# A change to a kernel

A Trainium2 kernel in raw Bass. Each change is traced through the code before it is run; then its result is given, and at the end why.

## The inputs

From the reference program:

~~~python
D_MODEL = 1024
BATCH = 1
SEQ = 256
DEPTH = 2
GRID_W = 64
CTX_LEN = 256
EPS = 1e-6
ROPE_BASE = 10000.0
F32 = jnp.float32
ML_HEADS = 4
ML_QK = 128
ML_V = 256
ML_CHUNK = 64
ML_QKW = ML_HEADS * ML_QK
ML_W = ML_HEADS * ML_V
SSD_HEADS = 16
SSD_P = 64
SSD_N = 64
SSD_GROUPS = 2
SSD_HPG = SSD_HEADS // SSD_GROUPS
SSD_CONV = 5
SSD_CHUNK = 64
SSD_W = SSD_HEADS * SSD_P
SSD_GN = SSD_GROUPS * SSD_N
SSD_XBC = SSD_W + 2 * SSD_GN
MLA_HEADS = 8
MLA_NOPE = 64
MLA_ROPE = 32
MLA_V = 64
MLA_Q_RANK = 384
MLA_KV_RANK = 256
MLA_SCALE = (MLA_NOPE + MLA_ROPE) ** -0.5
Q_BLOCK = 128
RW_HEADS = 16
RW_N = 64
RW_DECAY_RANK = 64
RW_A_RANK = 64
RW_GATE_RANK = 128
RW_W = RW_HEADS * RW_N
N_EXPERTS = 16
N_GROUPS = 4
EXPERTS_PER_GROUP = N_EXPERTS // N_GROUPS
TOP_K = 2
EXPERT_FF = 512
AB_SPLITS = (ML_QKW, ML_QKW, ML_W, ML_W, 2 * ML_HEADS, 2 * ML_HEADS, SSD_W, SSD_XBC, 2 * SSD_HEADS)
AB_IN = sum(AB_SPLITS)
AB_OUT = ML_W + SSD_W
MLA_IN = sum(MLA_SPLITS)
RW_IN = sum(RW_SPLITS)
~~~

The reference program's inputs, by name, type and shape:

~~~text
x: float32 [1, 256, 1024]
c: float32 [1, 1024]
ctx: float32 [1, 256, 1024]
c_ctx: float32 [1024]
w_mod: float32 [2, 1024, 6144]
b_mod: float32 [2, 6144]
norm_g: float32 [2, 4, 1024]
ab_w_in: float32 [1, 1024, 5424]
ab_w_out: float32 [1, 2048, 1024]
ml_i_bias: float32 [1, 2, 4]
ml_f_bias: float32 [1, 2, 4]
ml_norm: float32 [1, 1024]
ssd_conv_w: float32 [1, 5, 1280]
ssd_conv_b: float32 [1, 1280]
ssd_dt_bias: float32 [1, 2, 16]
ssd_a_log: float32 [1, 2, 16]
ssd_d: float32 [1, 16]
ssd_norm: float32 [1, 1024]
cd_w_in: float32 [1, 1024, 4128]
cd_w_out: float32 [1, 1536, 1024]
mla_qn: float32 [1, 384]
mla_w_uq: float32 [1, 384, 768]
mla_kvn: float32 [1, 256]
mla_w_ukv: float32 [1, 256, 1024]
rw_mu: float32 [1, 3456]
rw_w0: float32 [1, 2, 1024]
rw_w2: float32 [1, 2, 64, 1024]
rw_a0: float32 [1, 2, 1024]
rw_a2: float32 [1, 2, 64, 1024]
rw_g2: float32 [1, 128, 1024]
rw_kk: float32 [1, 1024]
rw_ka: float32 [1, 1024]
rw_rk: float32 [1, 16, 64]
rw_ln: float32 [1, 1024]
router_w: float32 [1024, 16]
router_bias: float32 [16]
exp_w_gate: float32 [2, 16, 1024, 512]
exp_w_up: float32 [2, 16, 1024, 512]
exp_w_down: float32 [2, 16, 512, 1024]
sh_w_gate: float32 [2, 1024, 512]
sh_w_up: float32 [2, 1024, 512]
sh_w_down: float32 [2, 512, 1024]
~~~

## The kernel

This version passes the check below. Parts that the changes do not touch are left out, as marked.

~~~python
from contextlib import ExitStack
import numpy as np
import concourse.bass as bass
from concourse import mybir
F32 = mybir.dt.float32
F32R = mybir.dt.float32r
ALU = mybir.AluOpType
ACT = mybir.ActivationFunctionType
AX = mybir.AxisListType
P = 128
D = 1024
KD = D // P
NC_, NL = 256, 256
T = NC_ + NL
# ... lines 15 to 43 left out
NVT = -(-NVEC // P)
# ... lines 45 to 48 left out
def constants():
# ... lines 50 to 57 left out
    same = (s // 16) == (t // 16)
# ... lines 59 to 69 left out
    one = np.ones((P, 2, 8, L), np.float32)
# ... lines 71 to 73 left out
    rows = NL // 64
    ang_row = np.repeat(np.arange(rows, dtype=np.float32), 64)
    ang_col = np.tile(np.arange(64, dtype=np.float32), rows)
# ... lines 77 to 81 left out
class Steps:
    def __init__(self, known):
        self.known, self.new, self.block = known, {}, 0
    def name(self, label):
        return label if label[0] == "let go" else (self.block, label)
# ... lines 87 to 99 left out
    def wait_ge(self, sem, value):
        if sem is not None and self.waited.get(id(sem), 0) < value:
            self.waited[id(sem)] = value
            self.e.wait_ge(sem, value)
def program(nc, A, out, known):
    steps = Steps(known)
    with ExitStack() as ctx:
# ... lines 107 to 157 left out
        banks = ctx.enter_context(nc.psum_tensor("banks", [P, 8, 512], F32))
        ps = [banks[:, i, :] for i in range(8)]
        def region(at, *shape, rows=P):
            n = int(np.prod(shape))
            assert at + n <= 35000
            return shaped(arena[0:rows, at:at + n], shape)
# ... lines 164 to 185 left out
        for i, (key, c_) in enumerate(widest):
# ... lines 187 to 206 left out
        for n_, c_ in (("rv", C_RV), ("r", C_R)):
# ... lines 208 to 220 left out
        def stream_weights(last):
            while issued[0] <= min(last + NSLOT, len(pieces) - 1):
                i = issued[0]
                if i >= NSLOT:
                    sp.wait_ge(*at(("let go", i - NSLOT)))
# ... lines 226 to 228 left out
        def let_go(key):
            return ("let go", piece_at[key])
# ... lines 231 to 273 left out
        def mms(o, pairs, first=True, last=True):
            for n, (a, b) in enumerate(pairs):
                m = nc.tensor.matmul(o, a, b, start=first and n == 0, stop=last and n == len(pairs) - 1)
# ... lines 277 to 281 left out
        def vadd(o, a, b):
            return nc.vector.tensor_tensor(o, a, b, ALU.add)
# ... lines 284 to 292 left out
        class Norm:
            def __init__(self, tag, n, cols, dim, at_, sums, spread, rooms=4):
# ... lines 295 to 297 left out
                self.sq = region(at_, rooms, T)
                self.root = region(at_ + rooms * T, P)[:, 0:cols // 4]
# ... lines 300 to 307 left out
            def sum_quarters(self, k, quarters=range(4), first=None, last=None):
# ... lines 309 to 311 left out
                for i, q in enumerate(quarters):
# ... lines 313 to 343 left out
        def load_all():
            xin = region(0, TT, D)
            rows = region(4096, NVT, P)
# ... lines 347 to 352 left out
            def issue_small():
# ... lines 354 to 359 left out
                for n_, k_ in VEC_PARTS:
# ... lines 361 to 365 left out
                    while at < k_:
                        r = (a0 + at) % P
                        m = min(k_ - at, P - r)
                        load(nc.scalar, rows[r:r + m, (a0 + at) // P, :], src[at:at + m, :])
# ... lines 370 to 375 left out
            def pe_():
# ... lines 377 to 387 left out
                for t in range(NVT):
                    n = min(P, NVEC - t * P)
                    nc.tensor.transpose(ps[(4, 6, 7)[t]][:, 0:n], rows[0:n, t, :], ident[0:n, 0:n]).then_inc(pe_done, pe.tick(("vecT", t)))
# ... lines 391 to 438 left out
        def add_bias(l, r0, r1, dst, o):
            b0 = VEC["b_mod"] + 48 * l
            bias = vec[:, b0 + r0:b0 + r1].unsqueeze(2).to_broadcast([P, r1 - r0, 2])
            dve.step(vadd(dst, o[:, 2 * r0:2 * r1].rearrange("p (m s) -> p m s", s=2), bias))
# ... lines 443 to 449 left out
        def modulation():
            rows = region(30000, 4, 512)
            def pe_():
                row_sums(0, 0, ps[1])
                norm_u.spread_out()
                for m in range(1, 5):
                    if m < 4:
                        row_sums(0, m, ps[1 + m])
                    turn_row(0, m - 1, rows[:, m - 1], ps[0])
            def shift_job(j):
                return (j // 2, j % 2, slice(256 * (j % 2), 256 * (j % 2) + 256))
            def act_():
                norm_u.take_root()
                for m in range(4):
                    copy_row(0, m, ps[1 + m], rows[:, m])
# ... lines 465 to 530 left out
        def residual_modulated(r, v, y, a, shift, dst, c0=0, beside=None, sp_=None):
# ... lines 532 to 547 left out
            def dve_():
                r.invert()
                r.spread_landed(dve)
                for k in range(KD):
# ... lines 552 to 555 left out
                    vadd(h[:, k, c0:T], h[:, k, c0:T], y[:, k, c0:T]).then_inc(dve_done, dve.tick(("h", k)))
# ... lines 557 to 570 left out
        a_gates = region(30816, 3, T, rows=32)
        a_zero_row = region(1024, D)
        a_cb = region(9216, 2, 4, T)
        a_rows = region(30816, 7, T, rows=32)
# ... lines 575 to 617 left out
        def project_gates():
            def pe_():
                w, w_dt = weights("gates"), weights(("x", 2))
                for k in range(KD):
                    for rows, x in ((slice(0, 8), w[:, k, 0:8]), (slice(32, 40), w[:, k, 8:16]), (slice(64, 96), w_dt[:, k, 256:288])):
                        m = nc.tensor.matmul(ps[0][rows, :], x, a_u_plain[:, k, :], start=k == 0, stop=k == KD - 1)
                    m.then_inc(pe_done, pe.tick(("u used", k), *((("pg", 0), let_go("gates")) if k == KD - 1 else ())))
                for j in range(N_GATE_JOBS):
# ... lines 626 to 636 left out
                    else:
                        pe.wait_ge(*at(("w low", j)))
                        pairs = []
                        for k in range(KD):
                            pairs += three(high[:, k, :], low[:, k, :], u_high[:, k, :], u_low[:, k, :])
                        m = mms(o, pairs)
# ... lines 643 to 671 left out
            def sp_():
                load(nc.sync, a_mask, A["maskneg"])
                for i, (n_, m) in enumerate((("ml_i_bias", 8), ("ml_f_bias", 8), ("ssd_dt_bias", 32), ("ssd_a_log", 32))):
                    load(nc.sync, a_bias[0:m, i:i + 1], A[n_].rearrange("l a (h o) -> (l a h) o", o=1))
                with nc.allow_non_contiguous_dma(reason="a few words"):
                    for hf in range(2):
                        load(nc.sync, a_cols[64 * hf:64 * hf + 64, 16:24],
                             A["ssd_d"][0:1, hf::2].to_broadcast([64, 8]))
# ... lines 680 to 684 left out
        def soft(x, tmp, out, sign, tag):
# ... lines 686 to 695 left out
            dve.step(vadd(tmp[3], tmp[3], tmp[0]))
# ... lines 697 to 703 left out
        def scans(src, dst_f, dst_b, op, first):
# ... lines 705 to 708 left out
            dve.step(nc.vector.tensor_tensor_scan(dst_b[:, 0:NC_][:, ::-1], unit.to_broadcast([n, NC_]),
                                                  src[1][:, 0:NC_][:, ::-1], first, *how))
            dve.step(nc.vector.tensor_tensor_scan(dst_b[:, NC_:T][:, ::-1], unit.to_broadcast([n, NL]),
                                                  src[1][:, NC_:T][:, ::-1], dst_b[:, 0:1], *how))
# ... lines 713 to 719 left out
        def project_rest():
# ... lines 721 to 726 left out
            def mlstm_rows():
# ... lines 728 to 734 left out
                dve.step(vsub(gb, x, bb), "g rows")
                mf, mb = a_negm[:, 0], a_negm[:, 1]
                scans((gf, gb), mf, mb, ALU.max, 0.0)
                for b, m, e in ((bf, mf, 0), (bb, mb, 1)):
                    dve.step(vadd(tmp[0], b, m))
                    dve.step(nc.vector.tensor_scalar(a_em[:, e], tmp[0], -87.0, None, ALU.max), ("m", e))
                dve.step(nc.vector.tensor_scalar(a_negm, a_negm, -1.0, None, ALU.mult))
            def ssd_rows():
# ... lines 743 to 747 left out
                dve.step(nc.vector.tensor_copy(dt_rows, dt), "B rows")
# ... lines 749 to 771 left out
            def turn_rows():
                pe.wait_ge(*at("g rows"))
                pe.wait_ge(*at("B rows"))
                pe.wait_ge(*at("em rows"))
                for d, g in enumerate((gf, gb)):
# ... lines 777 to 780 left out
                for i, r in enumerate((a_brow[:, 0], a_brow[:, 1], dt_rows)):
# ... lines 782 to 786 left out
            def pe_():
                for j, (key, f) in enumerate(jobs):
# ... lines 789 to 791 left out
                    if key[0] == "v":
                        for tt in range(TT):
# ... lines 794 to 796 left out
                            c, pairs = slice(tt * P, tt * P + P), []
                            for k in range(2):
                                pairs += three(u_high[:, 2 * f + k, c], u_low[:, 2 * f + k, c], high[:, k, :], low[:, k, :])
                            m = mms(ps[t % 5], pairs, f == 0, f == 3)
# ... lines 801 to 804 left out
                    else:
                        if j >= 5:
                            pe.wait_ge(*at(("pr", "read", j - 5)))
                        pairs = []
                        for k in range(KD):
                            pairs += three(high[:, k, :], low[:, k, :], u_high[:, k, :], u_low[:, k, :])
                        mms(ps[j % 5], pairs).then_inc(pe_done, pe.tick(("pr", j), ("used", J)))
# ... lines 812 to 821 left out
            def act_():
# ... lines 823 to 839 left out
                for j, (key, f) in enumerate(jobs):
                    if j == 4:
                        for e in range(2):
                            act.wait_ge(*at(("m", e)))
                            nc.scalar.activation(a_em[:, e], a_em[:, e], ACT.Exp, scale=-1.0).then_inc(act_done, act.tick("em rows"))
# ... lines 845 to 884 left out
        def mlstm():
# ... lines 886 to 888 left out
            def head(it):
                return divmod(it, 2)
# ... lines 891 to 896 left out
            def token_tile(it, t):
                hd, _ = head(it)
                return a_h[:, t, hd * MLV:(hd + 1) * MLV]
            def pe_():
# ... lines 901 to 908 left out
                def exponents(it):
                    hd, d = head(it)
# ... lines 911 to 918 left out
                for it in range(n):
                    hd, d = head(it)
# ... lines 921 to 924 left out
                    for i, t in enumerate(tile_order[d]):
                        pe.wait_ge(*at(("tile out", 4 * it + i - 3)))
                        of = sources(d, t)
                        for k, s in enumerate(of):
# ... lines 929 to 932 left out
            def act_():
                def exponentials_row(it, i):
                    hd, d = head(it)
# ... lines 936 to 941 left out
                for it in range(n):
                    hd, d = head(it)
                    for i, t in enumerate(tile_order[d]):
                        if it + 1 < n:
                            exponentials_row(it + 1, i)
                        at_ = 4 * it + i
                        if d == 0:
                            act.wait_ge(*at(("inv", at_)))
                            nc.scalar.activation(token_tile(it, t), tile_bank(it, i)[:, 0:MLV], ACT.Copy, scale=head_inv[:, at_:at_ + 1]).then_inc(
                                act_done, act.tick(("tile out", at_)))
                        else:
                            act.wait_ge(*at(("tile out", at_)))
                            act.wait_ge(*at(("head square", TT * hd + i - 2)))
                            nc.scalar.activation(scratch[:, 256 * (i % 2):256 * (i % 2) + MLV], token_tile(it, t), ACT.Square,
                                                 accum_out=head_sums[:, TT * hd + t:TT * hd + t + 1]).then_inc(
                                act_done, act.tick(("head square", TT * hd + i)))
            def dve_():
                def mask(it):
# ... lines 960 to 962 left out
                    vadd(ps[4], ps[3], a_mask[:, it % 2]).then_inc(dve_done, dve.tick(("masked", it)))
                def weights_row(it, i):
                    hd, d = head(it)
# ... lines 966 to 971 left out
                def finish_tile(it, i):
                    hd, d = head(it)
                    t, at_ = tile_order[d][i], 4 * it + i
                    dve.wait_ge(*at(("num", it, i)))
                    inv, den = head_inv[:, at_:at_ + 1], tile_bank(it, i)[:, MLV:MLV + 1]
                    dve.step(nc.vector.tensor_tensor(inv, c_em[:, d, t, d * MLH + hd:d * MLH + hd + 1], den, ALU.max))
                    dve.step(nc.vector.scalar_tensor_tensor(inv, den, -1.0, inv, ALU.mult, ALU.max))
                    dve.step(nc.vector.reciprocal(inv, inv), ("inv", at_))
                    if d == 1:
                        o = token_tile(it, t)
                        dve.wait_ge(*at(("tile out", 4 * (it - 1) + t)))
                        nc.vector.scalar_tensor_tensor(o, tile_bank(it, i)[:, 0:MLV], inv, o, ALU.mult, ALU.add).then_inc(
                            dve_done, dve.tick(("tile out", at_)))
# ... lines 985 to 1001 left out
        def mlstm_out():
# ... lines 1003 to 1018 left out
            def act_():
                nc.scalar.activation(head_sums, head_sums, ACT.Sqrt, bias=epsc[:], scale=1.0 / MLV).then_inc(act_done, act.tick("head roots"))
                act.wait_ge(*at("head inverses"))
# ... lines 1022 to 1025 left out
            def dve_():
                dve.wait_ge(*at("head roots"))
                dve.step(nc.vector.reciprocal(head_sums, head_sums), "head inverses")
# ... lines 1029 to 1073 left out
        def ssd():
            n = 2 * SSH
            weights_of = [a_e[:, 0], a_e[:, 1], region(14336, 4, T)]
            def head(it):
                hd, d = divmod(it, 2)
                return hd, d, hd // 2, hd % 2
            def pe_():
                def expo(it):
                    hd, d, _, _ = head(it)
# ... lines 1083 to 1091 left out
                for it in range(n):
                    hd, d, p, hf = head(it)
                    if it + 2 < n:
                        expo(it + 2)
                    if hf == 0 and d == 0 and p >= 2:
                        pe.wait_ge(*at(("y read", p - 2)))
                    o = ps[4 + p % 2][64 * hf:64 * hf + 64]
                    for k, (s, spans) in enumerate(SPAN[d]):
                        pe.wait_ge(*at(("W", it, s)))
                        for i, (c0, c1) in enumerate(spans):
# ... lines 1102 to 1105 left out
            def act_():
                for it in range(n):
                    hd, d, _, _ = head(it)
# ... lines 1109 to 1114 left out
            def dve_():
                def mask(it):
# ... lines 1117 to 1120 left out
                    vadd(masked[:, it % 2], ps[it % 4], a_mask[:, it % 2]).then_inc(dve_done, dve.tick(("masked", it)))
                mask(0)
                for it in range(n):
                    hd, d, p, hf = head(it)
# ... lines 1125 to 1184 left out
        def out_projection(l, mix, kt, c0, y, w_at, norm_y):
# ... lines 1186 to 1191 left out
            def pe_():
                for t in range(16):
                    j, q = divmod(t, 4)
                    pe.wait_ge(*at(("w low", t)))
                    for f in range(2):
                        c = slice(f * P, (f + 1) * P)
                        pairs = []
                        for k in range(kq):
                            pe.wait_ge(*at(("mix low", q * kq + k)))
                            pairs += three(w_high[:, t % 2, k, c], w_low[:, t % 2, k, c], mix_high[:, q * kq + k, :], mix_low[:, q * kq + k, :])
                        m = mms(ps[2 * j + f][:, 0:n], pairs, q == 0, q == 3)
# ... lines 1203 to 1288 left out
        def moe_block(l, c0, next_norm=None):
# ... lines 1290 to 1321 left out
            def sp_():
# ... lines 1323 to 1326 left out
                def load_half(i, h, expert, **how):
                    p, k = i % 3, slice(4 * h, 4 * h + 4)
                    for w, name in enumerate(("exp_w_gate", "exp_w_up")):
                        rows = A[name][l, bass.ds(expert, 1) if i else slice(0, 1)].rearrange("o (p h k) n -> p (o h) (k n)", p=P, h=2)
                        nc.sync.dma_start(expert_weights(p, w)[:, k, :].rearrange("p (h k) n -> p h (k n)", h=1), rows[:, h:h + 1, :],
# ... lines 1332 to 1341 left out
                for k in range(2):
                    sp.wait_ge(*at(("let go", piece_at[("sh", l, k)])))
                load_half(2, 0, third)
                load_half(2, 1, third)
                sp.wait_ge(*at(("let go", piece_at[("sh", l, 2)])))
# ... lines 1347 to 1372 left out
            def pe_():
# ... lines 1374 to 1436 left out
                for t in range(nt if l == 0 else 0):
                    pe.wait_ge(*at(("y scaled", t)))
                    for k in range(KD):
                        at_ = 256 * (k % 2) + P * (t % 2)
                        m = nc.tensor.transpose(ps[4 * (t // 2) + k // 2][:, at_:at_ + P], m_ysh[:, t, k * P:(k + 1) * P], ident[:])
# ... lines 1442 to 1573 left out
            def rank_of(x, out, a, tag):
# ... lines 1575 to 1581 left out
                dve.step(vadd(g_, g_, e_))
                dve.step(v.tensor_reduce(out, g_, AX.X, ALU.add))
            def route_masks():
                v = nc.vector
                dve.wait_ge(*at("affinities"))
                dve.step(vadd(flat16[sel], flat16[aff], m_bias.unsqueeze(1).to_broadcast([P, nt, NE])))
# ... lines 1588 to 1600 left out
            def route_slots():
# ... lines 1602 to 1611 left out
                dve.step(vadd(upto, upto, number))
# ... lines 1613 to 1731 left out
        b_att, b_y = b_mix[:, 0:4, :], b_mix[:, 4:12, :]
# ... lines 1733 to 1742 left out
        lat = slice(NC_, T)
# ... lines 1744 to 1746 left out
        def project_mla():
# ... lines 1748 to 1780 left out
            def dve_():
# ... lines 1782 to 1787 left out
                nc.vector.tensor_copy(n_kr[r, 0, 0:NC_], ps[5][r, 0:NC_]).then_inc(dve_done, dve.tick())
                vmul(n_kr[r, 0, lat], ps[5][r, lat], b_rope[r, 0, :]).then_inc(dve_done, dve.tick())
                dve.step(vmul(n_kr[r, 1, lat], ps[5][r2, lat], b_rope[r2, 1, :]))
                vadd(n_kr[r, 0, lat], n_kr[r, 0, lat], n_kr[r, 1, lat]).then_inc(dve_done, dve.tick())
# ... lines 1792 to 1816 left out
        def attention_heads():
# ... lines 1818 to 1836 left out
            def dve_():
                one = nc.vector.scalar_tensor_tensor
                for hd in range(AH):
# ... lines 1840 to 1844 left out
                    vadd(n_qh[r, hd, :], n_qh[r, hd, :], t).then_inc(dve_done, dve.tick())
            def act_():
                for hd in range(AH):
                    act.wait_ge(*at(("k", hd // 2)))
                    rows = slice(64 * (hd % 2), 64 * (hd % 2) + 64)
                    nc.scalar.activation(n_kh[0:64, hd, :], ps[4 + hd // 2 % 2][rows, :], ACT.Copy).then_inc(act_done, act.tick(("k read", hd)))
# ... lines 1851 to 1932 left out
        def project_rwkv():
# ... lines 1934 to 1950 left out
            def spread_keys(k0):
                pe.wait_ge(*at("kinv"))
                for hf in range(2):
                    for k in range(k0, k0 + 4):
                        q = 32 * (k % 4)
                        pe.wait_ge(*at(("kn", k - 4)))
                        r = q + 2 * (k // 4) + hf
                        m = nc.tensor.matmul(ps[3 + k % 4][64 * hf:64 * hf + 64, :], ident[q:q + 32, r:r + 1].to_broadcast([32, 64]),
                                             root[q:q + 32, :], start=True, stop=True, tile_position=(q, 64 * hf))
                m.then_inc(pe_done, pe.tick(*[("kspread", k) for k in range(k0, k0 + 4)]))
            def pe_():
                for j, (_, _, dst, _) in enumerate(jobs):
# ... lines 1963 to 1965 left out
                    pairs = []
                    for k in range(KD):
                        pairs += three(w_high[j % 2][:, k, :], w_low[j % 2][:, k, :], um_high[k][:, c0:T], um_low[:, k, c0:T])
                    mms(ps[j % 3][:, c0:T], pairs).then_inc(pe_done, pe.tick(("rw", j)))
# ... lines 1970 to 1982 left out
            def pool_():
# ... lines 1984 to 1988 left out
                for j, (key, f, _, _) in enumerate(jobs):
# ... lines 1990 to 1992 left out
                nc.gpsimd.memset(st[1]["S"], 0.0).then_inc(pool_done, pool.tick())
                pool.wait_ge(*at(("rw", last_job)))
                nc.gpsimd.memset(b_y, 0.0).then_inc(pool_done, pool.tick())
                nc.gpsimd.memset(st[0]["S"], 0.0).then_inc(pool_done, pool.tick())
            def act_():
# ... lines 1998 to 2004 left out
                for j, (_, _, dst, _) in enumerate(jobs):
# ... lines 2006 to 2022 left out
            def dve_():
                for i, x in enumerate(("rw_w0", "rw_a0")):
# ... lines 2025 to 2027 left out
                for j, (_, _, dst, m) in enumerate(jobs):
# ... lines 2029 to 2033 left out
                    dve.step(vadd(t, x[:, :, 0:256], x[:, :, 2:258]))
# ... lines 2035 to 2045 left out
                stream_weights(piece_at[("r", 1)] - NSLOT)
                sp.wait_ge(*at(let_go(("r", 0))))
                load(nc.sync, b_w2, A["rw_w2"].rearrange("l a r n -> (l a r) n"))
                load(nc.sync, b_a2, A["rw_a2"].rearrange("l a r n -> (l a r) n"))
                sp.wait_ge(*at(("rw", last_job)))
                load(nc.sync, b_restart, A["restart"])
            block(pe_, act_, dve_, pool_, sp_)
        def spread_heads(o, k, rows):
            for hf in range(2):
                m = nc.tensor.matmul(o[64 * hf:64 * hf + 64, :], ident[0:16, 2 * k + hf:2 * k + hf + 1].to_broadcast([16, 64]), rows,
                                     start=True, stop=True)
            return m
        def make_pick(pick):
            nc.gpsimd.memset(pick, 0.0).then_inc(pool_done, pool.tick("pick cleared"))
            pool.wait_ge(*at("pick cleared"))
            nc.gpsimd.tensor_copy(pick[:, 14:16], blockones[:, 0:P:64]).then_inc(pool_done, pool.tick("pick"))
        def staging(d):
            def at(i):
                a = 512 * i
                flat = arena[:, 24064 + a:24064 + a + 8 * L] if d == 0 else ringflat[:, a:a + 8 * L]
                return flat.rearrange("p (h t) -> p h t", t=L)
            s = {n_: at(i) for i, n_ in enumerate(
                ("a0", "a1", "r0", "r1", "vt", "Ot", "RB", "RK", "D", "Dt", "D2", "D2t", "T", "S", "A", "t", "Pinv", "AK", "bt", "kt"))}
            s.update(b=s["A"], k=s["t"])
            s.update(D4=s["D"], D4t=s["Dt"], D8t=s["D2t"], N=s["D"], V1=s["D2"], V2=s["D2t"], V3=s["Dt"], U=s["D2t"])
            s["W"] = (scratch[:] if d == 0 else arena[:, 0:512]).rearrange("p (h t) -> p h t", t=L)
            place = {n_: i for i, n_ in enumerate(("a0", "a1", "r0", "r1", "vt", "Ot", "RB", "RK", "D", "Dt", "D2", "D2t", "T", "S", "A"))}
            def beside(x, y):
                a, b = 512 * place[x], 512 * place[y]
                flat = arena[:, 24064 + a:] if d == 0 else ringflat[:, a:]
                return flat[:, 0:2 * (b - a)].rearrange("p (s h t) -> p h s t", s=2, t=L) if b - a == 512 else \
                    flat[:, 0:2 * (b - a)].rearrange("p (s x) -> p s x", s=2)[:, :, 0:512].rearrange("p s (h t) -> p h s t", t=L)
            s["T D2"] = beside("D2", "T")
            s["S b"] = beside("S", "A")
            s["a0 r0"], s["a1 r1"] = beside("a0", "r0"), beside("a1", "r1")
            flat = arena[:, 34304 + 16 * d:34320 + 16 * d]
# ... lines 2082 to 2088 stand in the diff
            next_seg, j = front or (None, None)
            now = [dict(s, a=s[f"a{n % 2}"], r=s[f"r{n % 2}"], **{"a r": s[f"a{n % 2} r{n % 2}"]}, end=s[f"end{n % 2}"], sw=s[f"a{1 - n % 2}"], G=s[f"r{1 - n % 2}"],
                        Pexc=s[f"a{1 - n % 2}"], Pinc=s[f"r{1 - n % 2}"], next_a=s[f"a{1 - n % 2}"], next_r=s[f"r{1 - n % 2}"],
                        next_end=s[f"end{1 - n % 2}"]) for s in st]
            bank_no = {}
            def at_(label):
                return at((n,) + label)
            def at_last(label):
                return at((n - 1,) + label)
            def view(d, n_):
                i, side = bank_no[n_]
                if side is None:
                    return ps[4 * d + i].rearrange("p (h t) -> p h t", t=L)
                pair = banks[:, 4 * d + i:4 * d + i + 2, :].rearrange("p b (h s t) -> p (b h) s t", s=2, t=L)
                return pair if side == 2 else pair[:, :, side, :]
            def first_column(seg, j, d):
                return seg * 256 + (j * L if d == 0 else 192 - j * L)
            def chunk(x, seg, j, d, base=0):
                c = first_column(seg, j, d) - base
                return x[:, :, c:c + L]
            def half(d, hf, n_):
                x = hf if d == 0 or n_ in natural else 1 - hf
                return slice(64 * x, 64 * x + 64)
            def pe_round():
                def take_bank(n_):
                    bank_no[n_] = banks_taken[0] % 4, None
                    banks_taken[0] += 1
                def take_pair(n_, left, right):
                    if banks_taken[0] % 4 == 3:
                        banks_taken[0] += 1
                    i = banks_taken[0] % 4
                    banks_taken[0] += 2
                    bank_no[n_], bank_no[left], bank_no[right] = (i, 2), (i, 0), (i, 1)
                def bank_free(n_, d, *users):
                    i, side = bank_no[n_]
                    for b in (i, i + 1) if side == 2 else (i,):
                        for m, user in bank_user[d].get(b, ()):
                            pe.wait_ge(*at((m, user + " read", d)))
                        bank_user[d][b] = tuple((n, u) for u in users or (n_,))
                def head(n_, pairs, d, p, hf):
                    for q, (a, b) in enumerate(pairs):
                        rows = half(d, hf, a)
                        m = nc.tensor.matmul(view(d, n_)[half(d, hf, n_), p, :], now[d][a][rows, p, :], now[d][b][rows, p, :],
                                             start=q == 0, stop=q == len(pairs) - 1)
                    return m
# ... lines 2134 to 2141 stand in the diff
                        for d, hf in four:
                            rows = half(d, hf, a)
                            m = nc.tensor.matmul(view(d, n_)[half(d, hf, left), p, :, :], now[d][a][rows, p, :], now[d][b][rows, p, :, :],
                                                 start=True, stop=True)
                    m.then_inc(pe_done, pe.tick(*[(n, x + " product", d) for x in (left, right) for d in range(2)]))
                def each_wide(n_, a, b, left, right, d):
                    for p in range(8):
                        for hf in range(2):
                            rows = half(d, hf, a)
                            m = nc.tensor.matmul(view(d, n_)[half(d, hf, left), p, :, :], now[d][a][rows, p, :], now[d][b][rows, p, :, :],
                                                 start=True, stop=True)
                    m.then_inc(pe_done, pe.tick((n, left + " product", d), (n, right + " product", d)))
                def each(n_, pairs, d):
                    for p in range(8):
                        for hf in range(2):
                            m = head(n_, pairs, d, p, hf)
                    m.then_inc(pe_done, pe.tick((n, n_ + " product", d)))
                def turned(n_, x):
                    for p in range(8):
                        for d, hf in four:
                            rows = slice(64 * hf, 64 * hf + 64)
                            m = nc.tensor.matmul(view(d, n_)[half(d, hf, n_), p, :], x[d][rows, p, :], ident[rows, rows], start=True, stop=True)
                    m.then_inc(pe_done, pe.tick((n, n_ + " product", 0), (n, n_ + " product", 1)))
                def low_rank(n_, w, x):
                    for p in range(8):
                        for d, hf in ((0, 0), (1, 1), (0, 1), (1, 0)):
                            rows, c = slice(64 * d, 64 * d + 64), first_column(next_seg, j, d)
                            m = nc.tensor.matmul(view(d, n_)[64 * hf:64 * hf + 64, p, :], w[rows, p * P + 64 * hf:p * P + 64 * hf + 64],
                                                 x[rows, c:c + L], start=True, stop=True)
                    m.then_inc(pe_done, pe.tick((n, n_ + " product", 0), (n, n_ + " product", 1)))
                def ready(n_, d, *labels):
                    bank_free(n_, d)
                    for label in labels:
                        pe.wait_ge(*at_((label, d)))
                if main:
                    take_bank("X")
                    for d in range(2):
                        bank_free("X", d)
                        pe.wait_ge(*at_last(("a", d)))
                        pe.wait_ge(*at_last(("b", d)))
                    both("X", [("b", "a")])
                    take_bank("bt")
                    for d in range(2):
                        bank_free("bt", d)
                    turned("bt", [s["b"] for s in st])
                    take_pair("W1 Xt", "W1", "Xt")
                    for d in range(2):
                        bank_free("W1 Xt", d, "W1", "Xt")
                        pe.wait_ge(*at_last(("S", d)))
                    both_wide("W1 Xt", "a", "S b", "W1", "Xt")
                    take_bank("kt")
                    for d in range(2):
                        bank_free("kt", d)
                        pe.wait_ge(*at_last(("k", d)))
                    turned("kt", [s["k"] for s in st])
                    if seg == 1:
                        take_pair("AK RK", "AK", "RK")
                        for d in range(2):
                            bank_free("AK RK", d, "AK", "RK")
                            pe.wait_ge(*at_last(("r", d)))
                        both_wide("AK RK", "k", "a r", "AK", "RK")
                    else:
                        take_bank("AK")
                        for d in range(2):
                            bank_free("AK", d)
                        both("AK", [("k", "a")])
                    take_bank("D2")
                    for d in range(2):
                        ready("D2", d, "D", "Dt")
                        each("D2", [("Dt", "D")], d)
                    take_bank("D2t")
                    for d in range(2):
                        ready("D2t", d)
                        each("D2t", [("D", "Dt")], d)
                if front:
                    take_bank("z")
                    for d in range(2):
                        bank_free("z", d)
                    low_rank("z", b_w2, b_tw)
                if seg == 1:
                    take_bank("RB")
                    for d in range(2):
                        bank_free("RB", d)
                        pe.wait_ge(*at_last(("r", d)))
                    both("RB", [("b", "r")])
                if main:
                    take_pair("D4 T2", "D4", "T2")
                    for d in range(2):
                        bank_free("D4 T2", d, "D4", "T2")
                        for label in ("T1", "D2", "D2t"):
                            pe.wait_ge(*at_((label, d)))
                        each_wide("D4 T2", "D2t", "T D2", "D4", "T2", d)
                    take_bank("D4t")
                    for d in range(2):
                        ready("D4t", d)
                        each("D4t", [("D2", "D2t")], d)
                    take_bank("vt")
                    for d in range(2):
                        bank_free("vt", d)
                    turned("vt", [chunk(b_v, seg, i, d) for d in range(2)])
                    take_bank("T4")
                    for d in range(2):
                        ready("T4", d, "T2", "D4t")
                        each("T4", [("D4t", "T")], d)
                    take_bank("D8t")
                    for d in range(2):
                        ready("D8t", d, "D4")
                        each("D8t", [("D4", "D4t")], d)
                if front:
                    take_bank("za")
                    for d in range(2):
                        bank_free("za", d)
                    low_rank("za", b_a2, b_al)
                if main:
                    take_bank("W")
                    for d in range(2):
                        ready("W", d, "AK", "vt")
                        each("W", [("AK", "vt")], d)
                    take_bank("T8")
                    for d in range(2):
                        ready("T8", d, "T4", "D8t")
                        each("T8", [("D8t", "T")], d)
                    take_bank("N")
                    for d in range(2):
                        ready("N", d, "T8", "Ot")
                        each("N", [("Ot", "T")], d)
                    take_bank("V1")
# ... lines 2269 to 2295 stand in the diff
                def copied(n_, d):
                    act.wait_ge(*at_((n_ + " product", d)))
                    nc.scalar.activation(now[d]["W" if n_ == "W1" else n_], view(d, n_), ACT.Copy).then_inc(
                        act_done, act.tick((n, n_, d), (n, n_ + " read", d)))
                def squashed(n_, d, dst, label, i):
                    x = now[d][dst]
                    act.wait_ge(*at_((n_ + " product", d)))
                    for p in range(8):
                        m = nc.scalar.activation(x[:, p, :], view(d, n_)[:, p, :], ACT.Tanh, scale=0.5,
                                                 bias=half_bias[:, i, 8 * d + p:8 * d + p + 1])
                    m.then_inc(act_done, act.tick((n, n_ + " read", d), (n, "tanh " + n_, d)))
                    act.wait_ge(*at_(("tanh " + n_, d)))
                    fn(d, label, x, x, scale=0.5, bias=0.5)
                def decays(d):
                    s = now[d]
                    act.wait_ge(*at_(("G-sw", d)))
                    fn(d, "Pinv", s["Pinv"], s["G"], ACT.Exp, scale=LWC)
                    fn(d, "Pinc", s["Pinc"], s["G"], ACT.Exp, scale=-LWC)
                    fn(d, "Pexc", s["Pexc"], s["Pexc"], ACT.Exp, scale=-LWC)
                if main:
                    for d in range(2):
                        copied("bt", d)
                    copied("W1", 1)
                    act.wait_ge(*at_(("Xt read", 0)))
                    copied("W1", 0)
                    for d in range(2):
                        copied("kt", d)
                    for d in range(2):
                        copied("D2", d)
                    for d in range(2):
                        copied("D2t", d)
                if front:
                    for d in range(2):
                        squashed("z", d, "sw", "sw", 0)
                if main:
                    for d in range(2):
                        act.wait_ge(*at_(("T2 read", d)))
# ... lines 2333 to 2335 left out
                    for d in range(2):
                        copied("vt", d)
# ... lines 2338 to 2342 left out
                if front:
                    decays(1)
                    for d in range(2):
                        squashed("za", d, "A", "A", 1)
# ... lines 2347 to 2350 left out
            def dve_round():
                v = nc.vector
                def go(ins, d, *names):
                    dve.step(ins, *[(n, n_, d) for n_ in names])
                def mask(d, k):
                    return b_rmask[:, d, k, :].unsqueeze(1).to_broadcast([P, 8, L])
                def masked(n_, source, d, k, *names):
                    dve.wait_ge(*at_((source + " product", d)))
                    go(vmul(now[d][n_], view(d, source), mask(d, k)), d, n_, *names)
                def scan_decay(d):
                    s = now[d]
                    dve.wait_ge(*at_(("sw", d)))
# ... lines 2363 to 2366 left out
                    go(v.tensor_tensor_scan(flat[0], flat[1], flat[2], 0.0, ALU.mult, ALU.add), d, "G")
                    go(vsub(s["Pexc"], s["G"], s["sw"]), d, "G-sw")
                def add_power(n_, d):
                    s = now[d]
                    dve.wait_ge(*at_((n_ + " product", d)))
                    go(vadd(s["T"], s["T"], view(d, n_)), d, n_, n_ + " read")
                def substituted(n_, d):
                    s = now[d]
                    dve.wait_ge(*at_(("V1", d)))
                    dve.wait_ge(*at_((n_ + " product", d)))
                    go(vadd(s[n_], view(d, n_), s["V1"]), d, n_, n_ + " read")
                if main:
                    for d in range(2):
                        masked("D", "X", d, 2, "X read")
                    for d in range(2):
                        if d:
                            dve.wait_ge(*at_(("W1 read", d)))
                        masked("Dt", "Xt", d, 4)
                        masked("Ot", "Xt", d, 5, "Xt read")
                    for d in range(2):
                        masked("AK", "AK", d, 0, "AK read")
                        if seg == 1:
                            masked("RK", "RK", d, 1, "RK read")
                    for d in range(2):
                        go(vadd(now[d]["T"], now[d]["D"], stackid[:].unsqueeze(1).to_broadcast([P, 8, L])), d, "T1")
                    if seg == 1:
                        for d in range(2):
                            masked("RB", "RB", d, 1, "RB read")
                    for d in range(2):
                        add_power("T2", d)
                if front:
                    for d in range(2):
                        scan_decay(d)
                if main:
                    for d in range(2):
                        add_power("T4", d)
                    for d in range(2):
                        s = now[d]
                        dve.wait_ge(*at_(("W1", d)))
                        dve.wait_ge(*at_(("W product", d)))
                        go(vadd(s["W"], s["W"], view(d, "W")), d, "W", "W read")
                    for d in range(2):
                        add_power("T8", d)
                if front:
                    for d in range(2):
                        s = now[d]
                        dve.wait_ge(*at_(("Pexc", d)))
                        go(v.scalar_tensor_tensor(s["next_a"], s["Pexc"], -1.0, chunk(b_kk, next_seg, j, d), ALU.mult, ALU.mult), d, "a")
                        go(v.tensor_copy(s["next_end"], s["Pinc"][:, :, (L - 1) * (1 - d)]), d, "end")
                    for d in range(2):
                        s = now[d]
                        dve.wait_ge(*at_(("A kk", d)))
                        go(vmul(s["b"], s["A"], s["Pinv"]), d, "b")
                if main:
# ... lines 2421 to 2431 stand in the diff
                        if next_seg == 1:
                            go(vmul(s["next_r"], s["Pinc"], chunk(b_r, 1, j, d, NC_)), d, "r")
                    for d in range(2):
                        s = now[d]
                        dve.wait_ge(*at_(("t k", d)))
                        go(vmul(s["k"], s["t"], s["Pinv"]), d, "k")
                if main:
                    for d in range(2):
                        s = now[d]
                        end = s["end"].unsqueeze(2).to_broadcast([P, 8, L])
                        dve.wait_ge(*at_(("S product", d)))
                        go(vadd(s["S"], s["S"], view(d, "S")), d, "S read")
                        go(vmul(s["S"], s["S"], end), d, "S")
                    if seg == 1:
                        for d in range(2):
                            dve.wait_ge(*at_(("Y product", d)))
                            y = chunk(b_y, 1, i, d, NC_)
                            go(vadd(y, y, view(d, "Y")), d, "Y read")
            def pool_round():
                def go(ins, d, label):
                    pool.step(ins, (n, label, d))
                def across(x):
                    return x.unsqueeze(2).to_broadcast([P, 8, L])
                g = nc.gpsimd.tensor_tensor
                ka = vec[:, VEC["rw_ka"]:VEC["rw_ka"] + 8]
                if main:
                    pool.wait_ge(*at_(("RK product" if seg == 1 else "AK product", 1)))
                for d in range(2):
                    pool.wait_ge(*at_(("A", d)))
                    go(g(now[d]["t"], now[d]["A"], across(ka), ALU.mult), d, "A ka")
                    go(g(now[d]["A"], now[d]["A"], chunk(b_kk, next_seg, j, d), ALU.mult), d, "A kk")
                for d in range(2):
                    t = now[d]["t"]
                    go(g(t, t, across(ka1), ALU.add), d, "t")
                    go(g(t, t, chunk(b_k, next_seg, j, d), ALU.mult), d, "t k")
            return pe_round, act_round, dve_round, pool_round if front else None
        def rwkv_chunks():
            chunks = [(seg, j) for seg in range(2) for j in range(NC_ // L)]
# ... lines 2470 to 2485 left out
        def rwkv_out():
            asum, bonus, sq = (region(24064 + 2048 * i, KD, NL) for i in range(3))
            root, pick = region(30208, NL, rows=16), region(30464, 30)
# ... lines 2489 to 2510 left out
            def act_():
                for f in range(KD):
                    nc.scalar.activation(sq[:, f, :], b_y[:, f, :], ACT.Square).then_inc(act_done, act.tick(("y square", f)))
# ... lines 2514 to 2521 left out
            def dve_():
# ... lines 2523 to 2526 left out
                for f in range(KD):
                    a = asum[:, f, :]
                    dve.wait_ge(*at(("rate", 2 * f + 1)))
                    dve.step(vadd(a, a, bonus[:, f, :]))
# ... lines 2531 to 2533 left out
                for f in range(KD):
                    dve.wait_ge(*at(("ro", f)))
                    dve.step(vmul(bonus[:, f, :], b_v[:, f, lat], ps[f % 3][:, 0:NL]))
                    dve.step(one(b_y[:, f, :], b_y[:, f, :], col("rw_ln", f), ps[f % 3][:, NL:T], ALU.mult, ALU.mult), ("normed", f))
                    dve.step(vadd(b_y[:, f, :], b_y[:, f, :], bonus[:, f, :]))
                    dve.wait_ge(*at(("gate", f)))
                    vmul(b_y[:, f, :], b_y[:, f, :], ps[3 + f % 3][:, 0:NL]).then_inc(dve_done, dve.tick(("gated", f)))
# ... lines 2541 to 2573 left out
        out_projection_whole(1, b_mix, 12, NC_, b_out, norm_y1)
        residual_modulated(norm_y1, Norm("v", KD, NL, D, 12288, 5, 6), b_out, 1, 24, m_v, NC_, None, router_tables)
        moe_block(1, NC_)
# ... lines 2577 to 2596 left out
~~~

## The check

Each version is built for the chip and then run in the instruction-level simulator with its race detector on. The run must end, and the outputs must be finite and agree with the reference within bounds. A version can fail by a data race, a semaphore race, a deadlock, NaN or inf, wrong values, a read of memory that it has not written, or a refusal by the build. The simulator fills memory that was never written with NaN and refuses most reads of bytes that still belong to an earlier tile. The race detector takes semaphore waits and drains, with what follows from them, as order. Queue order serves between TensorE's matmuls and transposes, except in the row-tile case below; on another engine it does not order a compute instruction's write after an earlier compute instruction's read, whatever the distance. It also counts as data races, when nothing orders them, two engines on one PSUM bank and 32-partition quadrant, reads included; two matmuls from different row tiles of one tiling mode into one bank and quadrant; and two Pool instructions in which different Q7 cores both read or both write the same 16 partitions, the cores being counted from each operand's start partition. A wait on an engine's compute instruction covers its earlier compute instructions. Most reads of SBUF or PSUM bytes last written under another tensor's name are refused, padding included.

## Change 1, to the kernel above

~~~diff
--- before.py
+++ after.py
@@ -2082,7 +2082,7 @@
             s["end0"], s["end1"] = flat[:, 0:8], flat[:, 8:16]
             return s
         st = [staging(0), staging(1)]
-        natural = ("a", "b", "k", "r", "S", "Y1", "Y", "z", "za")
+        natural = ("a", "b", "k", "r", "S", "Y", "z", "za")
         banks_taken, bank_user = [0], [{}, {}]
         def rwkv_round(n, main, front):
             seg, i = main or (None, None)
@@ -2134,8 +2134,11 @@
                 four = (0, 0), (1, 1), (0, 1), (1, 0)
                 def both(n_, pairs):
                     for p in range(8):
-                        for d, hf in four:
-                            m = head(n_, pairs, d, p, hf)
+                        for q, (a, b) in enumerate(pairs):
+                            for d, hf in four:
+                                rows = half(d, hf, a)
+                                m = nc.tensor.matmul(view(d, n_)[half(d, hf, n_), p, :], now[d][a][rows, p, :], now[d][b][rows, p, :],
+                                                     start=q == 0, stop=q == len(pairs) - 1)
                     m.then_inc(pe_done, pe.tick((n, n_ + " product", 0), (n, n_ + " product", 1)))
                 def both_wide(n_, a, b, left, right):
                     for p in range(8):
@@ -2269,27 +2272,22 @@
                     for d in range(2):
                         ready("V1", d, "W")
                         each("V1", [("T", "W")], d)
-                if seg == 1:
-                    take_bank("Y1")
-                    for d in range(2):
-                        bank_free("Y1", d)
-                    both("Y1", [("S", "r")])
                 if main:
                     for one, x, ready_ in (("V2", "V1", ("V1", "N")), ("V3", "V2", ("V2",)), ("U", "V3", ("V3",))):
                         take_bank(one)
                         for d in range(2):
                             ready(one, d, *ready_)
                             each(one, [("N", x)], d)
+                if seg == 1:
+                    take_bank("Y")
+                    for d in range(2):
+                        ready("Y", d, "U", "vt", "RB", "RK")
+                    both("Y", [("S", "r"), ("U", "RB"), ("vt", "RK")])
                 if main:
                     take_bank("S")
                     for d in range(2):
                         ready("S", d, "U", "bt", "kt")
                     both("S", [("bt", "U"), ("kt", "vt")])
-                if seg == 1:
-                    take_bank("Y")
-                    for d in range(2):
-                        ready("Y", d, "RB", "RK")
-                    both("Y", [("U", "RB"), ("vt", "RK")])
             def act_round():
                 def fn(d, label, o, x, f=ACT.Copy, **kw):
                     nc.scalar.activation(o, x, f, **kw).then_inc(act_done, act.tick((n, label, d)))
@@ -2421,11 +2419,6 @@
                     for n_ in ("V2", "V3", "U"):
                         for d in range(2):
                             substituted(n_, d)
-                if seg == 1:
-                    for d in range(2):
-                        dve.wait_ge(*at_(("Y1 product", d)))
-                        y = chunk(b_y, 1, i, d, NC_)
-                        go(vadd(y, y, view(d, "Y1")), d, "Y1 read")
                 if front:
                     for d in range(2):
                         s = now[d]
~~~

### Trace

1. Hunks in order.
- Hunk 1: "Y1" leaves `natural`; this touches `half(d, hf, n_)` only for that name.
- Hunk 2: `both` loops p, then pair q, then `four`, in place of p, `four`, pair. It touches the matmul order for banks X, AK, RB, Y, S.
- Hunk 3: the Y1 bank and its product go. Y moves ahead of S, takes three pairs ("S","r"), ("U","RB"), ("vt","RK"), and waits on U, vt, RB, RK. It touches `banks_taken`, `bank_user`, PE waits and the "Y product" tick.
- Hunk 4: the DVE wait on "Y1 product", the add into `b_y` and the tick "Y1 read" go.

2. Row tiles per matmul. `half` gives x = hf when d == 0 or the name is in `natural`, else 1 - hf. The rows come from `half(d, hf, a)`, the output partitions from `half(d, hf, n_)`. Each operand is 64 partitions, so the row tile is 0 (partitions 0-63) or 64 (partitions 64-127). `view(d, n_)` is `ps[4*d + i]`, so d = 0 and d = 1 use different banks. L = 64, from 8*L = 512 in `staging`.

For the new Y, the output is natural: partitions 64*hf for both d.
- d = 0: all three pairs use rows 64*hf. One row tile per output half.
- d = 1, pair ("S","r"): "S" is natural, rows 64*hf.
- d = 1, pairs ("U","RB") and ("vt","RK"): "U" and "vt" are not natural, rows 64*(1-hf).

So for d = 1, hf = 0, the accumulation group into bank 4+i, partitions 0-63, columns 64p..64p+63, has its first matmul from row tile 0 and the next two from row tile 64. For hf = 1 the group into partitions 64-127 starts from row tile 64 and continues from row tile 0.

3. Did the passing version mix row tiles in one bank and quadrant? Old Y1: ("S","r") only, rows hf into output hf, one tile per half. Old Y: "U" and "vt", both 1-hf for d = 1, so one tile per half. S: "bt", "kt" both non-natural, one tile per half. X: rows hf, output 1-hf for d = 1, a fixed map. Each bank there takes each output half from one row tile. Reuse of a bank across names goes through `bank_free`, whose wait on the reader's "read" tick follows the earlier product's completion. The separate Y1 bank kept the two row tiles apart; the merge removes that separation.

4. The new Y loop by hand, p = 0, bank i for d = 0 and 4+i for d = 1:
- q = 0: (0,0) row 0 to bank i, 0-63; (1,1) row 64 to bank 4+i, 64-127; (0,1) row 64 to bank i, 64-127; (1,0) row 0 to bank 4+i, 0-63. All with start.
- q = 1: (0,0) row 0 to bank i, 0-63; (1,1) row 0 to bank 4+i, 64-127; (0,1) row 64 to bank i, 64-127; (1,0) row 64 to bank 4+i, 0-63.
- q = 2: as q = 1, with stop.

Question: does anything order (q=0, d=1, hf=1; row 64) against (q=1, d=1, hf=1; row 0), both writing bank 4+i, quadrants 2 and 3? They stand four instructions apart on the PE queue. The only `then_inc` in `both` is on the last matmul after the p loop, and there is no wait inside the loops. All twelve matmuls per p have the shape 64 rows by 64 output columns, so the tiling mode is the same. The Trainium skill, page "PSUM — Partial Sum Buffer", states that different row tiles cannot access one PSUM bank at the same time, that software must synchronise them, and that two such writes into one bank and quadrant raise the collision error. The check excludes queue order across row tiles and counts this pair as a data race. Distance in the queue does not close it. The same pair recurs for hf = 0, at p = 4, at p = 7, and between q = 2 of one p and q = 0 of the next. It first arises in the first round with seg == 1.

5. Written-bits under the new order. A start matmul clears bits over the whole bank on its quadrants. In q = 0 the four starts hit bank i 0-63, bank 4+i 64-127, bank i 64-127, bank 4+i 0-63: disjoint bank and quadrant regions. No start follows in these regions until p + 1, by which time group p has issued all its matmuls. For S with two pairs the same holds. Single-pair calls X, AK, RB issue in the same order as before. Accumulation flags give no wrong sum.

6. Values. Old: y += S·r, then y += U·RB + vt·RK. New: the three terms are summed in PSUM in the natural layout, where Y1 and Y both were, and added once through `go(vadd(y, y, view(d, "Y")), d, "Y read")`. S must be the value before the update. Y is issued before the S product, and DVE's `vadd(s["S"], s["S"], view(d, "S"))` waits on "S product", a later PE instruction, which covers the Y matmuls. Correct, and ordered.

7. Waits for Y's reads. S from the last round: `pe.wait_ge(*at_last(("S", d)))` before W1 Xt. r: `at_last(("r", d))` before AK RK when seg == 1. U, vt, RB, RK: named in `ready`, and each label is ticked by `substituted`, `copied` and `masked`. "U" aliases D2t and is written before the tick. All covered.

8. Waits removed with Y1. The DVE wait on "Y1 product" ordered PE's read of r ahead of later writes. `now["r"]` is `r{n%2}`; in round n + 1 that buffer is `G`, `Pinc`, `next_r`, first written by DVE's `scan_decay`, after DVE waited "S product" and "Y product" in round n. Within round n, `next_r` is the other buffer. The write of `b_y` follows Pool's memset in an earlier block; the block boundary lines are left out. Two adds to `y` for d = 0 and d = 1 go through `dve.step` as before. Nothing new is left open here.

9. Bank rotation and deadlock. One bank fewer per seg == 1 round shifts `banks_taken`. With four banks, Y reuses the bank of V1 (order V1, V2, V3, U, Y), waiting "V1 read" from ACT in left-out lines; S reuses V2's, waiting "V2 read" from `substituted`, earlier in DVE's stream than its wait on "S product". Next round's X reuses V3's bank, bt U's, and the pair W1 Xt waits on "Y read" or "S read" of the prior round, both ticked at DVE's end. `take_pair` skips index 3. DVE waits "S product" before "Y product"; Y completes earlier. No cycle shows in the printed lines. "Y1 read" has no remaining user, since `bank_user` never records Y1.

10. Weighing. Operands, engines and space are unchanged, values and written-bits hold, and no deadlock appears. The finding of step 4 is present on every schedule: for d = 1 the Y group writes one bank and quadrant from row tile 0 and row tile 64 with no semaphore between. The forecast is a data race on PSUM in the first seg == 1 round.

Verdict before the run: it fails with a data race (chance of passing: 6 in 100).

### Result

The version failed with a data race.

~~~text
PsumBankConflict: PSUM bank conflict (core 0): PE WRITE(banks) and the earlier PE WRITE(banks) both use PSUM bank 4, partitions 64-95, and nothing orders them: the earlier instruction is PE instruction #9689 and engine PE is only synchronized with PE instructions through #9687. PSUM collision: two Tensor Engine matmuls from different row tiles (stationary operands at SBUF partitions 64 and 0, tiling mode 64x64) write the same PSUM bank quadrant (partitions 64-127 and 64-127) without ordering. The PE array runs different row tiles of one tiling mode concurrently; on trn2 this is NRT error 1004 (PSUM_COLLISION) at 4 or more fp32 columns per matmul and silently wrong sums at 1-2 columns.
Prior Instruction I-17562 :  PE Matmult out=[dt.float32@banks_set+264192:[[4096, 64], [1, 64]]] in=[dt.float32@ring_set+787968:[[12288, 64], [1, 64]], dt.float32@ring_set+793088:[[12288, 64], [1, 64]]] start_tensor_calc=True stop_tensor_calc=False tile_size=(64, 64) tile_position=(64, 64) 
Current Instruction I-17566 :  PE Matmult out=[dt.float32@banks_set+264192:[[4096, 64], [1, 64]]] in=[dt.float32@ring_set+3072:[[12288, 64], [1, 64]], dt.float32@ring_set+5632:[[12288, 64], [1, 64]]] start_tensor_calc=False stop_tensor_calc=False tile_size=(64, 64) tile_position=(0, 64) 
~~~

## Trying a fix

Step 4 found this fault. The prior matmul I-17562, tile_position (64, 64), is pair ("S","r") for d = 1, hf = 1; the current I-17566, at (0, 64), is ("U","RB"). Both write bank 4, partitions 64-127. PE needs a completion wait at each row-tile switch, also between successive p.

~~~diff
--- before.py
+++ after.py
@@ -2135,5 +2135,9 @@
                 def both(n_, pairs):
                     for p in range(8):
-                        for q, (a, b) in enumerate(pairs):
+                        ordered = pairs[1:] + pairs[:1] if n_ == "Y" and p % 2 else pairs
+                        for q, (a, b) in enumerate(ordered):
+                            if n_ == "Y" and q == 1 + p % 2:
+                                m.then_inc(pe_done, pe.tick((n, "Y turn", p)))
+                                pe.wait_ge(*at_(("Y turn", p)))
                             for d, hf in four:
                                 rows = half(d, hf, a)
~~~

Even p takes S, U, vt and odd p takes U, vt, S, so row tiles switch only inside a p, where PE waits for its last matmul. Between successive p the tile stays the same. Each group still starts and stops once, so the written-bits hold. The new risks are eight more PE counts per seg == 1 round, likely absorbed by the label table, the changed order of sums, and a fault hidden behind the shifted banks. None shows in print. Chance of passing: 87 in 100.

The patched version passed the check.

The run confirms the merged Y with its eight waits per seg == 1 round and the forecast's guess that the table takes the new labels; the patched version was not run on a chip. The patch cures the fault. It gives up overlap: each wait also holds back d = 0, whose banks take each half from one row tile. No other printed call of `both` needs mending.

## Why change 1 failed

The deciding rule is that matmuls from different row tiles of one tiling mode need a wait or an explicit drain between them before they share a bank and quadrant. It comes from the Trainium skill, "PSUM — Partial Sum Buffer". Before the change each bank half of Y1 and of Y was fed from one row tile, and `bank_free` ordered bank reuse.

A chip would likely be harmed: that page reports error 1004 at 4 or more columns per matmul (not run on a chip).

The trace in hindsight. Steps 2 and 4 decided it, naming the reported pair four matmuls apart. Step 1 is wrong to count X, AK and RB among the banks whose matmul order hunk 2 touches: each of those calls has one pair, so its order is unchanged, as step 5 says.

Step 6 holds: the S product is issued after the Y matmuls, so DVE's wait on "S product" covers their reads of S.

The patched version keeps the merged Y, its place ahead of S, the missing Y1 and the pair-outer loop of `both`, with the pair order turned for odd p of Y. Its pass bears out steps 5, 6 and 9 in result: no wrong value and no deadlock appeared. Steps 8 and 9 rested partly on left-out lines, ACT's "V1 read" tick and the block boundary before `b_y`.

To carry over. When matmul pairs are merged into one PSUM accumulation group with operands of fewer than 128 partitions, compute each stationary operand's start partition for every direction and half.
